# FFN step order per layer, and the scheduling of the start-up work that runs beside the first weight loads

A Trainium2 kernel in Tile, reviewed for correctness before it was run.

## The reference

~~~python
import jax, jax.numpy as jnp
from jax import lax
import numpy as np
D_MODEL = 2048
BATCH = 1
SEQ = 256
DEPTH = 1
CHUNK = 64
N_MEM = 256
HG_WIDTH = D_MODEL // 2
HG_KDIM = 128
HG_HEADS = HG_WIDTH // HG_KDIM
HG_VDIM = HG_WIDTH // HG_HEADS
LRU_WIDTH = D_MODEL // 2
LRU_BLOCKS = 8
LRU_BLOCK = LRU_WIDTH // LRU_BLOCKS
CONV_WIDTH = 4
LRU_C = 8.0
XA_HEADS = 4
XA_HEAD_DIM = D_MODEL // XA_HEADS
D_FF = 256 * ((8 * D_MODEL // 3 + 255) // 256)
N_BRANCH = 2
IN_COLS = 4 * HG_WIDTH + 2 * LRU_WIDTH + N_BRANCH * D_MODEL
EPS = 1e-6
kernel_name = 'hybrid_hgrn2_rglru_gated_merge_macaron'
def rms_norm(x, g):
    xf = x.astype(jnp.float32)
    y = xf * lax.rsqrt(jnp.mean(xf * xf, axis=-1, keepdims=True) + EPS)
    return (y * g.astype(jnp.float32)).astype(x.dtype)
def swiglu(h, w_up, w_down):
    gate, up = jnp.split(h @ w_up, 2, axis=-1)
    return (jax.nn.silu(gate) * up) @ w_down
def hgrn2_chunked(q, f_logit, v, lb):
    B, S, H, K = q.shape
    V = v.shape[-1]
    nc = S // CHUNK
    qf = jax.nn.silu(q.astype(jnp.float32))
    f = lb + (1.0 - lb) * jax.nn.sigmoid(f_logit.astype(jnp.float32))
    log_f = jnp.log(f)
    k = 1.0 - f
    vf = v.astype(jnp.float32)
    def to_chunks(t):
        return t.reshape(B, nc, CHUNK, H, t.shape[-1]).transpose(1, 0, 3, 2, 4)
    tri = jnp.tril(jnp.ones((CHUNK, CHUNK), dtype=bool))
    def step(state, inp):
        qc, kc, vc, gc = inp
        b = jnp.cumsum(gc, axis=2)
        o_inter = jnp.einsum('bhtk,bhkv->bhtv', qc * jnp.exp(b), state)
        rel = b[:, :, :, None, :] - b[:, :, None, :, :]
        decay = jnp.where(tri[None, None, :, :, None], jnp.exp(jnp.minimum(rel, 0.0)), 0.0)
        scores = jnp.einsum('bhtk,bhsk,bhtsk->bhts', qc, kc, decay)
        o_intra = jnp.einsum('bhts,bhsv->bhtv', scores, vc)
        b_last = b[:, :, -1, :]
        k_dec = kc * jnp.exp(b_last[:, :, None, :] - b)
        state = jnp.exp(b_last)[..., None] * state + jnp.einsum('bhsk,bhsv->bhkv', k_dec, vc)
        return state, o_inter + o_intra
    state0 = jnp.zeros((B, H, K, V), jnp.float32)
    _, o = lax.scan(step, state0, (to_chunks(qf), to_chunks(k), to_chunks(vf), to_chunks(log_f)))
    return o.transpose(1, 0, 3, 2, 4).reshape(B, S, H, V)
def rglru_branch(xb, gate, conv_w, conv_b, wa, ba, wx, bx, lam):
    B, S, W = xb.shape
    xp = jnp.pad(xb, ((0, 0), (CONV_WIDTH - 1, 0), (0, 0)))
    xc = conv_b
    for j in range(CONV_WIDTH):
        xc = xc + xp[:, CONV_WIDTH - 1 - j:CONV_WIDTH - 1 - j + S, :] * conv_w[j]
    blocks = xc.reshape(B, S, LRU_BLOCKS, LRU_BLOCK)
    r = jax.nn.sigmoid((jnp.einsum('bsnh,nhk->bsnk', blocks, wa).reshape(B, S, W) + ba).astype(jnp.float32))
    i = jax.nn.sigmoid((jnp.einsum('bsnh,nhk->bsnk', blocks, wx).reshape(B, S, W) + bx).astype(jnp.float32))
    log_a = LRU_C * r * jax.nn.log_sigmoid(lam.astype(jnp.float32))
    a = jnp.exp(log_a)
    mult = jnp.sqrt(-jnp.expm1(2.0 * log_a))
    mult = jnp.where((jnp.arange(S) == 0)[None, :, None], 1.0, mult)
    u = xc.astype(jnp.float32) * i * mult
    def combine(c1, c2):
        a1, b1 = c1
        a2, b2 = c2
        return (a1 * a2, a2 * b1 + b2)
    _, h = lax.associative_scan(combine, (a, u), axis=1)
    return (h * jax.nn.gelu(gate.astype(jnp.float32))).astype(xb.dtype)
def cross_attention(h, m, wq, wkv, wo):
    B, S, D = h.shape
    M = m.shape[1]
    q = (h @ wq).reshape(B, S, XA_HEADS, XA_HEAD_DIM)
    k, v = jnp.split(m @ wkv, 2, axis=-1)
    k = k.reshape(B, M, XA_HEADS, XA_HEAD_DIM)
    v = v.reshape(B, M, XA_HEADS, XA_HEAD_DIM)
    s = jnp.einsum('bshd,bmhd->bhsm', q, k).astype(jnp.float32) * (XA_HEAD_DIM ** -0.5)
    p = jax.nn.softmax(s, axis=-1).astype(v.dtype)
    o = jnp.einsum('bhsm,bmhd->bshd', p, v).reshape(B, S, D)
    return o @ wo
def setup_inputs(seed: int = 0) -> dict:
    key = jax.random.key(seed)
    ks = jax.random.split(key, 32)
    f32 = jnp.float32
    def nrm(k, shape, fan_in):
        return jax.random.normal(k, shape, f32) * (fan_in ** -0.5)
    def gain(k, shape):
        return 1.0 + 0.05 * jax.random.normal(k, shape, f32)
    def bias(k, shape):
        return 0.01 * jax.random.normal(k, shape, f32)
    u = jax.random.uniform(ks[16], (DEPTH, LRU_WIDTH), f32, minval=0.9, maxval=0.999)
    p = u ** (1.0 / LRU_C)
    lam = jnp.log(p) - jnp.log1p(-p)
    return {
        'x': jax.random.normal(ks[0], (BATCH, SEQ, D_MODEL), f32),
        'mem': jax.random.normal(ks[1], (BATCH, N_MEM, D_MODEL), f32),
        'ffn1_norm': gain(ks[2], (DEPTH, D_MODEL)),
        'ffn1_w_up': nrm(ks[3], (DEPTH, D_MODEL, 2 * D_FF), D_MODEL),
        'ffn1_w_down': nrm(ks[4], (DEPTH, D_FF, D_MODEL), D_FF),
        'mix_norm': gain(ks[5], (DEPTH, D_MODEL)),
        'w_in': nrm(ks[6], (DEPTH, D_MODEL, IN_COLS), D_MODEL),
        'b_gate': bias(ks[7], (DEPTH, N_BRANCH, D_MODEL)),
        'hgrn_lb_logits': 0.5 * jax.random.normal(ks[8], (DEPTH + 1, HG_WIDTH), f32),
        'hgrn_norm': gain(ks[9], (DEPTH, HG_WIDTH)),
        'conv_w': 0.5 * jax.random.normal(ks[10], (DEPTH, CONV_WIDTH, LRU_WIDTH), f32),
        'conv_b': bias(ks[11], (DEPTH, LRU_WIDTH)),
        'lru_wa': nrm(ks[12], (DEPTH, LRU_BLOCKS, LRU_BLOCK, LRU_BLOCK), LRU_BLOCK),
        'lru_ba': bias(ks[13], (DEPTH, LRU_WIDTH)),
        'lru_wx': nrm(ks[14], (DEPTH, LRU_BLOCKS, LRU_BLOCK, LRU_BLOCK), LRU_BLOCK),
        'lru_bx': bias(ks[15], (DEPTH, LRU_WIDTH)),
        'lru_lambda': lam,
        'w_branch_a': nrm(ks[17], (DEPTH, HG_WIDTH, D_MODEL), HG_WIDTH),
        'w_branch_b': nrm(ks[18], (DEPTH, LRU_WIDTH, D_MODEL), LRU_WIDTH),
        'w_out': nrm(ks[19], (DEPTH, D_MODEL, D_MODEL), D_MODEL),
        'xattn_norm': gain(ks[20], (DEPTH, D_MODEL)),
        'mem_norm': gain(ks[21], (DEPTH, D_MODEL)),
        'xattn_wq': nrm(ks[22], (DEPTH, D_MODEL, D_MODEL), D_MODEL),
        'xattn_wkv': nrm(ks[23], (DEPTH, D_MODEL, 2 * D_MODEL), D_MODEL),
        'xattn_wo': nrm(ks[24], (DEPTH, D_MODEL, D_MODEL), D_MODEL),
        'ffn2_norm': gain(ks[25], (DEPTH, D_MODEL)),
        'ffn2_w_up': nrm(ks[26], (DEPTH, D_MODEL, 2 * D_FF), D_MODEL),
        'ffn2_w_down': nrm(ks[27], (DEPTH, D_FF, D_MODEL), D_FF),
        'final_norm': gain(ks[28], (D_MODEL,)),
    }
def reference(x, mem, ffn1_norm, ffn1_w_up, ffn1_w_down, mix_norm, w_in, b_gate,
              hgrn_lb_logits, hgrn_norm, conv_w, conv_b, lru_wa, lru_ba, lru_wx, lru_bx,
              lru_lambda, w_branch_a, w_branch_b, w_out, xattn_norm, mem_norm, xattn_wq,
              xattn_wkv, xattn_wo, ffn2_norm, ffn2_w_up, ffn2_w_down, final_norm):
    B, S, D = x.shape
    lb_table = jnp.cumsum(jax.nn.softmax(hgrn_lb_logits.astype(jnp.float32), axis=0), axis=0)
    splits = [HG_WIDTH, 2 * HG_WIDTH, 3 * HG_WIDTH, 4 * HG_WIDTH,
              4 * HG_WIDTH + LRU_WIDTH, 4 * HG_WIDTH + 2 * LRU_WIDTH]
    for l in range(DEPTH):
        x = x + 0.5 * swiglu(rms_norm(x, ffn1_norm[l]), ffn1_w_up[l], ffn1_w_down[l])
        h = rms_norm(x, mix_norm[l])
        proj = h @ w_in[l]
        q_a, f_a, i_a, g_a, x_b, gate_b, gates = jnp.split(proj, splits, axis=-1)
        lb = lb_table[l].reshape(HG_HEADS, HG_KDIM)
        o_a = hgrn2_chunked(q_a.reshape(B, S, HG_HEADS, HG_KDIM),
                            f_a.reshape(B, S, HG_HEADS, HG_KDIM),
                            i_a.reshape(B, S, HG_HEADS, HG_VDIM), lb)
        o_a = rms_norm(o_a, hgrn_norm[l].reshape(HG_HEADS, HG_VDIM))
        y_a = (o_a.reshape(B, S, HG_WIDTH) * jax.nn.silu(g_a.astype(jnp.float32))).astype(x.dtype)
        y_b = rglru_branch(x_b, gate_b, conv_w[l], conv_b[l], lru_wa[l], lru_ba[l],
                           lru_wx[l], lru_bx[l], lru_lambda[l])
        g = jax.nn.sigmoid(gates.reshape(B, S, N_BRANCH, D) + b_gate[l])
        merged = g[:, :, 0, :] * (y_a @ w_branch_a[l]) + g[:, :, 1, :] * (y_b @ w_branch_b[l])
        x = x + merged @ w_out[l]
        x = x + cross_attention(rms_norm(x, xattn_norm[l]), rms_norm(mem, mem_norm[l]),
                                xattn_wq[l], xattn_wkv[l], xattn_wo[l])
        x = x + 0.5 * swiglu(rms_norm(x, ffn2_norm[l]), ffn2_w_up[l], ffn2_w_down[l])
    return rms_norm(x, final_norm)
_drawn_inputs = setup_inputs
def setup_inputs(seed=0):
    import zlib
    import numpy as np
    out = dict(_drawn_inputs(seed))
    spreads = {}
    factors = {'b_gate': 8.0,
     'hgrn_lb_logits': 3.172,
     'hgrn_norm': 3.807,
     'conv_b': 4.334,
     'lru_ba': 22.843,
     'lru_bx': 8.0,
     'xattn_norm': 8.0,
     'mem_norm': 8.0,
     'ffn2_norm': 2.937}
    for name, (base, spread) in spreads.items():
        noise = np.random.default_rng([zlib.crc32(name.encode()), seed]).standard_normal(out[name].shape)
        drawn = base * np.exp(spread * noise) if base else spread * noise
        out[name] = __import__('jax').numpy.asarray(drawn.astype(out[name].dtype))
    for name, factor in factors.items():
        out[name] = (out[name] * factor).astype(out[name].dtype)
    return out
~~~

## The kernel before

This version passed the check below.

Parts that the change does not touch are left out, as marked.

~~~python
from contextlib import ExitStack, contextmanager
from itertools import count
import concourse.bass as bass
import concourse.tile as tile
from concourse import mybir
from concourse._compat import with_exitstack
F32 = mybir.dt.float32
F32R = mybir.dt.float32r
ACT = mybir.ActivationFunctionType
ALU = mybir.AluOpType
P = 128
T = 256
D = 2048
KT = D // P
DFF = 5632
FT = DFF // P
NU = DFF // 256
NB = FT // 4
FAST = 12
EPS = 1e-6
HEADS = 4
HD = D // HEADS
LEVELS = [1, 2, 4, 8, 16, 32, 64]
BACC = {"dynamic_dma_scratch_size": 1024}
VEC = {}
_at = 0
for _name, _n in [
    ("ffn1_norm", 16), ("mix_norm", 16), ("xattn_norm", 16), ("mem_norm", 16),
    ("ffn2_norm", 16), ("hgrn_norm", 8), ("lb0", 8), ("lb1", 8), ("lam", 8), ("conv_w", 32),
    ("conv_b", 8), ("ba", 8), ("bx", 8),
    ("ident", P), ("masks", 64 * 5),
]:
    VEC[_name] = (_at, _n)
    _at += _n
NVEC = _at
PAD = 16
def ffn_order(fast):
    left = {"fast": fast, "up": NU - fast}
    begun = {"fast": None, "up": None}
    out, ended, down = [], [], []
    names = count()
    blocks = seen = 0
    def step(kind):
        if begun[kind] is None:
            begun[kind] = [next(names), 0]
            left[kind] -= 1
        g, i = begun[kind]
        out.append((kind, g, i))
        begun[kind] = [g, i + 1]
        if i == 3:
            ended.append(g)
            begun[kind] = None
    total = 4 * (NU + NB)
    while len(out) < total:
        fasts = sum(e[0] == "fast" for e in out)
        more = left["fast"] or begun["fast"]
        if more and fasts * (total - 12) < 4 * fast * (len(out) - 3):
            step("fast")
            continue
        if not down and not begun["up"]:
            ready = seen // 2 - blocks
            if ready >= 2 or (ready and not left["up"] and not more):
                n = min(2, ready)
                down = [("down", blocks, n, c, b) for c in range(4) for b in range(blocks, blocks + n)]
                blocks += n
        seen = len(ended)
        if down:
            out.append(down.pop(0))
        elif left["up"] or begun["up"]:
            step("up")
        elif more:
            step("fast")
    number = {g: i for i, g in enumerate(ended)}
    return [(e[0], number[e[1]], e[2]) if e[0] != "down" else e for e in out]
@with_exitstack
def block_kernel(ctx: ExitStack, tc: tile.TileContext, xT, xin, memT, vec, gfin, bgate, lruw, wu1, wd1, win, wv,
                 wg, wab, wout, wq, wk, wvm, wo, wu2, wd2, out_):
    nc = tc.nc
    pe, dve, act, sp = nc.tensor, nc.vector, nc.scalar, nc.sync
    def pool(name, bufs, **kw):
        return ctx.enter_context(tc.tile_pool(name=name, bufs=bufs, **kw))
    const = pool("const", 1)
    rawp = pool("raw", 3)
    hp = pool("h", 3)
    lp = pool("l", 3)
    slots = pool("slots", 24)
    small = pool("small", 2)
    psum = pool("psum", 8, space=bass.MemoryType.PSUM)
    scoped = {}
    @contextmanager
    def scope(**pools):
        with ExitStack() as inner:
            for name, bufs in pools.items():
                scoped[name] = inner.enter_context(tc.tile_pool(name=name, bufs=bufs, reuse_waits="tile"))
            yield
            scoped.clear()
    def slot(dt=F32, name="slot"):
        return slots.tile([P, 1024], dt, name=name, tag="slot")
    def t1(name="t1"):
        return scoped["tmp"].tile([P, T], F32, name=name, tag="t1")
    def bank(name="acc"):
        return psum.tile([P, 512], F32, name=name, tag="acc")
    vt = const.tile([P, NVEC], F32, name="vt")
    small_n = VEC["ident"][0]
    sp.dma_start(vt[:, :small_n], vec[:, :small_n])
    def col(name, i=0, n=1):
        a = VEC[name][0] + i
        return vt[:, a:a + n]
    ones = const.tile([P, P], F32, name="ones")
    dve.memset(ones, 1.0)
    warm = bank("warm")
    for _ in range(12):
        pe.matmul(warm[:, :P], ones, ones, start=True, stop=True)
    eps = const.tile([P, 1], F32, name="eps")
    act.activation(eps, ones[:, :1], ACT.Copy, scale=EPS)
    xt = [const.tile([P, 4 * T], F32, name=f"x{q}") for q in range(4)]
    x = [xt[k // 4][:, (k % 4) * T:(k % 4 + 1) * T] for k in range(KT)]
    ident = col("ident", 0, P)
    def split(h, l, raw):
        act.activation(h, raw, ACT.Copy)
        dve.tensor_tensor(out=l, in0=raw, in1=h.bitcast(F32), op=ALU.subtract)
    def split_tiles():
        return hp.tile([P, 2048], F32R, name="h", tag="h"), lp.tile([P, 2048], F32R, name="l", tag="l")
    plan, ahead = [], []
    order = ffn_order(FAST)
    def plan_ffn(name, wu, wd):
        for e in order:
            src = wd[e[4], e[3]] if e[0] == "down" else wu[e[1], e[2]]
            plan.append(((name,) + e, src, e[0] == "fast"))
    def plan_columns(name, w, which):
        plan.extend(((name, i), w[i], False) for i in which)
    def plan_rows(name, w, g):
        plan.extend(((name, g, kq), w[g, kq], False) for kq in range(w.shape[1]))
    plan_ffn("ffn1", wu1, wd1)
    for hf in range(2):
        for base in (8, 0):
            plan_columns("in", win, range(base + hf * 4, base + hf * 4 + 4))
        plan_rows("v", wv, hf)
        plan_columns("in", win, range(16 + hf * 4, 20 + hf * 4))
    for hf in range(2):
        for base in (24, 32):
            plan_columns("in", win, range(base + hf * 4, base + hf * 4 + 4))
    for name, w, n in (("gate", wg, 8), ("ab", wab, 8), ("out", wout, 4)):
        for g in range(n):
            plan_rows(name, w, g)
    plan_columns("q", wq, range(KT))
    plan_columns("k", wk, range(KT))
    for name, w in (("mv", wvm), ("o", wo)):
        for g in range(4):
            plan_rows(name, w, g)
    plan_ffn("ffn2", wu2, wd2)
    head = []
    planned = count()
    def weights(*key):
        while plan and len(ahead) < 2:
            i = next(planned)
            if i < len(head):
                head[i]()
            k, src, fast = plan.pop(0)
            ahead.append((k, prepare(src, fast, 4 if i == 0 else 1)))
        k, w = ahead.pop(0)
        assert k == key, (k, key)
        return w
    def prepare(src, fast, cuts=1):
        raw = rawp.tile([P, 2048], F32, name="raw", tag="raw")
        n = 2048 // cuts
        if not fast:
            h, l = split_tiles()
            for a in range(0, 2048, n):
                sp.dma_start(raw[:, a:a + n], src[:, a:a + n])
                split(h[:, a:a + n], l[:, a:a + n], raw[:, a:a + n])
            return h, l
        sp.dma_start(raw, src)
        td = scoped["td"].tile([P, 2048], F32, name="td", tag="td")
        bv, tv = (v.rearrange("p (i j n) -> p i j n", i=2, j=4) for v in (raw, td))
        dve.tensor_tensor(out=tv[:, :, :2], in0=bv[:, :, :1].broadcast_to([P, 2, 2, T]), in1=bv[:, :, 1:3],
                          op=ALU.subtract)
        dve.tensor_tensor(out=tv[:, :, 2], in0=bv[:, :, 2], in1=tv[:, :, 0], op=ALU.subtract)
        dve.tensor_tensor(out=tv[:, :, 3], in0=bv[:, :, 3], in1=tv[:, :, 2], op=ALU.subtract)
        out = []
        for i in range(2):
            h, l = split_tiles()
            split(h[:, :768], l[:, :768], raw[:, i * 1024 + 256:(i + 1) * 1024])
            split(h[:, 768:1792], l[:, 768:1792], td[:, i * 1024:(i + 1) * 1024])
            out.append((h, l))
        return out
    def product(xs, w, late=()):
        acc = bank()
        h, l = w
        for k in range(KT):
            if k == KT - 4:
                flush(late)
            pe.matmul(acc, h[:, k * P:(k + 1) * P], xs[k], start=k == 0, stop=False)
            pe.matmul(acc[:, :T], l[:, k * P:(k + 1) * P], xs[k][:, :T], start=False, stop=k == KT - 1)
        return acc
    def rows_product(accs, xs, w, k0, first, last):
        h, l = w
        for j in range(4):
            x = xs[k0 + j]
            for t in range(2):
                a, b = x[:, t * P:][:, :P], x[:, T + t * P:][:, :P]
                hj, lj = (v[:, j * 512:(j + 1) * 512] for v in (h, l))
                pe.matmul(accs[t], a, hj, start=first and j == 0, stop=False)
                pe.matmul(accs[t], b, hj, start=False, stop=False)
                pe.matmul(accs[t], a, lj, start=False, stop=last and j == 3)
    def flush(late):
        while late:
            late.pop(0)()
    def summed(acc, out=None, by=None):
        lo = t1("lo")
        act.activation(lo, acc[:, T:], ACT.Copy)
        out = t1("sum") if out is None else out
        dve.tensor_tensor(out=out, in0=acc[:, :T], in1=lo, op=ALU.add)
        if by is not None:
            dve.tensor_tensor(out=out, in0=out, in1=by, op=ALU.mult)
        return out
    class Operands:
        def __init__(self):
            self.tiles = []
            self.cur = None
        def new(self):
            if len(self.tiles) % 2 == 0:
                self.cur = slot(F32R, "ops")
            t = self.cur[:, (len(self.tiles) % 2) * 512:][:, :512]
            self.tiles.append(t)
            return t
        def add(self, src, gain=None):
            t = self.new()
            if gain is None:
                act.activation(t[:, :T], src, ACT.Copy)
                dve.tensor_tensor(out=t[:, T:], in0=src, in1=t[:, :T].bitcast(F32), op=ALU.subtract)
            else:
                act.activation(t[:, :T], src, ACT.Copy, scale=gain)
                dve.scalar_tensor_tensor(out=t[:, T:], in0=src, scalar=gain, in1=t[:, :T].bitcast(F32),
                                         op0=ALU.mult, op1=ALU.subtract)
            return t
        def add_two(self, acc):
            a = self.new()
            self.new()
            ov = self.cur.rearrange("p (z s c) -> p z s c", z=2, s=2)
            av = acc.rearrange("p (z c) -> p z c", z=2)
            act.activation(ov[:, :, 0], av, ACT.Copy)
            dve.tensor_tensor(out=ov[:, :, 1], in0=av, in1=ov[:, :, 0].bitcast(F32), op=ALU.subtract)
    class Squares:
        def __init__(self):
            self.ss = None
        def add(self, src):
            if self.ss is None:
                self.ss = small.tile([P, T], F32, name="ss", tag="ss")
                act.activation(self.ss, src, ACT.Square)
            else:
                s = t1("sq")
                act.activation(s, src, ACT.Square)
                dve.tensor_tensor(out=self.ss, in0=self.ss, in1=s, op=ALU.add)
        def rstd(self):
# ... lines 256 to 259 left out
            r = small.tile([P, T], F32, name="rstd", tag="rstd", bufs=3)
            dve.reciprocal(out=r, in_=std)
            return r
        def rstd_tokens(self):
# ... lines 264 to 266 left out
            std = small.tile([P, 2], F32, name="stdt", tag="stdt")
            act.activation(std, acc[:, :2], ACT.Sqrt, bias=eps, scale=1.0 / D)
            r = small.tile([P, 2], F32, name="rtok", tag="rtok")
            dve.reciprocal(out=r, in_=std)
            return r
    FFN_POOLS = dict(td=1, ev=1, hd=2, tmp=4)
    class TokenSquares:
        def __init__(self):
            self.ss = small.tile([P, 8 + PAD], F32, name="sst", tag="sst")[:, :8]
        def add(self, c):
            for t in range(2):
                name = "hd" if "hd" in scoped else "tmp2"
                junk = scoped[name].tile([P, 512], F32, name="junk", tag=name)
                act.activation(junk, xt[c][:, t * 512:(t + 1) * 512], ACT.Square,
                               accum_out=self.ss[:, t * 4 + c:t * 4 + c + 1])
        def rstd_tokens(self):
            std = small.tile([P, 2], F32, name="stdt", tag="stdt")
            dve.tensor_reduce(out=std, in_=self.ss.rearrange("p (t c) -> p t c", t=2), axis=mybir.AxisListType.X,
                              op=ALU.add)
            act.activation(std, std, ACT.Sqrt, bias=eps, scale=1.0 / D)
            r = small.tile([P, 2], F32, name="rtok", tag="rtok")
            dve.reciprocal(out=r, in_=std)
            return r
    def by_feature(r):
        diag = t1("diag")
        for t in range(2):
            dve.tensor_scalar(out=diag[:, t * P:(t + 1) * P], in0=ident, scalar1=r[:, t:t + 1], scalar2=None,
                              op0=ALU.mult)
        acc = bank()
        pe.matmul(acc[:, :T], ones, diag, start=True, stop=True)
        o = small.tile([P, T], F32, name="rstd", tag="rstd", bufs=3)
        act.activation(o, acc[:, :T], ACT.Copy)
        return o
    def turned(tile, n=2):
        accs = [bank(), bank()]
        for m in range(4):
            for t in range(2):
                pe.transpose(accs[m // 2][:, m % 2 * T + t * P:][:, :P], tile[:, t * 512 + m * P:][:, :P], ident)
        return accs
    def normed(ops, c, gain):
        accs = turned(xt[c])
        for m in range(4):
            ops.add(accs[m // 2][:, m % 2 * T:][:, :T], col(gain, 4 * c + m))
    def operand_pairs(src, gain, q):
        out = []
        xg = slot(name="xg")
        for i in range(2):
            g = xg[:, i * 512:(i + 1) * 512]
            for z in range(2):
                act.activation(g[:, z * T:][:, :T], src[i][:, z * T:(z + 1) * T], ACT.Copy,
                               scale=col(gain, 4 * q + 2 * i + z))
            h = slot(F32R, "xh")
            l = slot(F32R, "xl") if FAST else h[:, 512:]
            split(h[:, :512], l[:, :512], g)
            out.append((h, l))
        def fast():
            sums = slot(name="xs")
            for i, (h, l) in enumerate(out):
                a = [xg[:, i * 512 + j * P:][:, :P] for j in range(4)]
                s = [sums[:, i * 512 + j * P:][:, :P] for j in range(4)]
                for o, x, y, op in ((s[0], a[1], a[3], ALU.add), (s[1], s[0], a[0], ALU.subtract),
                                    (s[2], a[1], a[0], ALU.subtract), (s[3], a[2], s[1], ALU.subtract)):
                    dve.tensor_tensor(out=o, in0=x, in1=y, op=op)
                split(h[:, 512:], l[:, 512:], sums[:, i * 512:(i + 1) * 512])
        return out, fast if FAST else lambda: None
    def three(acc, a, b, ca, cb, n, start, stop):
        (ah, al), (bh, bl) = a, b
        ah, al = ah[:, ca:ca + P], al[:, ca:ca + P]
        bh, bl = bh[:, cb:cb + n], bl[:, cb:cb + n]
        first = pe.matmul(acc, ah, bh, start=start, stop=False)
        pe.matmul(acc, al, bh, start=False, stop=False)
        return first, pe.matmul(acc, ah, bl, start=False, stop=stop)
    SEVEN = [(2, 2, 0, 0), (5, 5, 0, 1), (6, 4, 3, 0), (0, 0, 2, 0), (4, 3, 2, 1), (7, 1, 1, 1), (3, 6, 1, 0)]
    in_order = mybir.DependencyInfo(mybir.DependencyClass.NoSync, mybir.DependencyReason.DATA)
    def ffn(name, pairs, sq, then, begin=()):
        hids = {}
        accs = {}
        late = []
        rstd = None
        def activate(g, gate, up):
            nonlocal rstd
            if rstd is None:
                rstd = sq.rstd_tokens()
            hid = scoped["hd"].tile([P, 512], F32, name="hid", tag="hd")
            for t in range(2):
                sg = t1("sg")
                act.activation(sg, gate[t], ACT.Silu, scale=rstd[:, t:t + 1])
                dve.scalar_tensor_tensor(out=hid[:, t * T:(t + 1) * T], in0=up[t], scalar=rstd[:, t:t + 1], in1=sg,
                                         op0=ALU.mult, op1=ALU.mult)
            late.append((2, lambda: turn(g, hid)))
        def turn(g, hid):
            acc = bank()
            for z in range(2):
                for t in range(2):
                    pe.transpose(acc[:, z * T + t * P:][:, :P], hid[:, t * T + z * P:][:, :P], ident)
            o = slot(F32R, "hidop")
            ov = o.rearrange("p (z s c) -> p z s c", z=2, s=2)
            av = acc.rearrange("p (z c) -> p z c", z=2)
            act.activation(ov[:, :, 0], av, ACT.Copy)
            dve.tensor_tensor(out=ov[:, :, 1], in0=av, in1=ov[:, :, 0].bitcast(F32), op=ALU.subtract)
            hids[g] = o
        def tick(flush=False):
            for i in range(len(late)):
                n, f = late.pop(0)
                if n > 1 and not flush:
                    late.append((n - 1, f))
                else:
                    f()
        for e in order:
            w = weights(name, *e)
            kind = e[0]
            if kind == "down" and any(2 * e[4] + i not in hids for i in range(2)):
                tick(True)
            if kind == "fast":
                g, piece = e[1:]
                if piece == 0:
                    accs[g] = [bank() for _ in range(4)]
                bk = accs[g]
                for i in range(2):
                    p = 2 * piece + i
                    for j, (a, b, n, half) in enumerate(SEVEN):
                        begins = p == 0 and all(o[2] != n for o in SEVEN[:j])
                        ends = p == 7 and all(o[2] != n for o in SEVEN[j + 1:])
                        m = three(bk[n][:, half * T:(half + 1) * T], pairs[p], w[i], a * P, b * T, T, begins, ends)
                        if j:
                            tc.add_manual_dep(m[0].ins, last.ins.name, in_order, reason="same bank")
                        last = m[1]
                if piece == 3:
                    c = t1("c")
                    act.activation(c, bk[2][:, :T], ACT.Copy)
                    ev = scoped["ev"].tile([P, 1280], F32, name="ev", tag="ev")
                    two = lambda v: v.rearrange("p (i n) -> p i n", i=2)
                    dve.tensor_tensor(out=two(ev[:, :512]), in0=two(bk[0]), in1=c[:, None, :].broadcast_to([P, 2, T]),
                                      op=ALU.add)
                    dve.tensor_tensor(out=ev[:, 512:768], in0=bk[3][:, :T], in1=ev[:, 256:512], op=ALU.add)
                    dve.tensor_tensor(out=two(ev[:, 768:]), in0=bk[2][:, None, T:].broadcast_to([P, 2, T]),
                                      in1=two(ev[:, 256:768]), op=ALU.add)
                    dve.tensor_tensor(out=ev[:, 512:1024], in0=bk[1], in1=ev[:, 512:1024], op=ALU.add)
                    activate(g, (ev[:, :T], ev[:, 512:768]), (ev[:, 768:1024], ev[:, 1024:]))
            elif kind == "up":
                g, piece = e[1:]
                if piece == 0:
                    accs[g] = [bank(), bank()]
                for k in range(4):
                    a = pairs[2 * piece + k // 2]
                    for t in range(2):
                        three(accs[g][t], a, w, k % 2 * T + t * P, k * 512, 512, piece + k == 0, piece + k == 6)
                if piece == 3:
                    activate(g, [b[:, T:] for b in accs[g]], [b[:, :T] for b in accs[g]])
            else:
                first, n, c, block = e[1:]
                if block == first:
                    accs["down"] = [bank(), bank()]
                for k in range(4):
                    o = hids[2 * block + k // 2]
                    a = o[:, k % 2 * 512:][:, :512]
                    for t in range(2):
                        three(accs["down"][t], (a[:, :T], a[:, T:]), w, t * P, k * 512, 512,
                              block == first and k == 0, block == first + n - 1 and k == 3)
                if block == first + n - 1:
                    for t in range(2):
                        o = xt[c][:, t * 512:(t + 1) * 512]
                        dve.scalar_tensor_tensor(out=o, in0=accs["down"][t], scalar=0.5, in1=o, op0=ALU.mult,
                                                 op1=ALU.add)
                    if block == NB - 1:
                        then(c)
            flush(begin)
            tick()
    pairs1, sq1 = [], TokenSquares()
    fast1 = []
    def head_x(q):
        src = slot(name="xf")
        n = 512 if q == 0 else 1024
        for a in range(0, 1024, n):
            sp.dma_start(src[:, a:a + n], xT[:, q * 1024 + a:][:, :n])
        new, fast = operand_pairs((src[:, :512], src[:, 512:]), "ffn1_norm", q)
        pairs1.extend(new)
        fast1.append(fast)
    def head_rest():
        sp.dma_start(vt[:, small_n:NVEC], vec[:, small_n:])
        for c in range(4):
            for t in range(2):
                sp.dma_start(xt[c][:, t * 512:(t + 1) * 512], xin[t * P:(t + 1) * P, c * 512:(c + 1) * 512])
            sq1.add(c)
        for f in fast1:
            f()
    head += [lambda q=q: head_x(q) for q in range(4)] + [head_rest]
    par = const.tile([P, 96], F32, name="par")
    lb, oml, c8, nc8 = (par[:, i * 8:(i + 1) * 8] for i in range(4))
    w = [par[:, 32 + i * 8:40 + i * 8] for i in range(8)]
    def parameters():
        l0, l1, lam = col("lb0", 0, 8), col("lb1", 0, 8), col("lam", 0, 8)
        dve.tensor_tensor(out=w[0], in0=l0, in1=l1, op=ALU.max)
        dve.tensor_tensor(out=w[1], in0=l0, in1=w[0], op=ALU.subtract)
        dve.tensor_tensor(out=w[2], in0=l1, in1=w[0], op=ALU.subtract)
        act.activation(w[1], w[1], ACT.Exp)
        act.activation(w[2], w[2], ACT.Exp)
        dve.tensor_tensor(out=w[2], in0=w[1], in1=w[2], op=ALU.add)
        dve.reciprocal(out=w[2], in_=w[2])
        dve.tensor_tensor(out=lb, in0=w[1], in1=w[2], op=ALU.mult)
        dve.tensor_scalar(out=oml, in0=lb, scalar1=-1.0, scalar2=1.0, op0=ALU.mult, op1=ALU.add)
        act.activation(w[3], lam, ACT.Abs)
        act.activation(w[3], w[3], ACT.Exp, scale=-1.0)
        dve.tensor_scalar(out=w[4], in0=w[3], scalar1=2.0, scalar2=None, op0=ALU.add)
        dve.reciprocal(out=w[4], in_=w[4])
        dve.tensor_tensor(out=w[4], in0=w[3], in1=w[4], op=ALU.mult)
        dve.tensor_tensor(out=w[5], in0=w[4], in1=w[4], op=ALU.mult)
        dve.tensor_scalar(out=w[6], in0=w[5], scalar1=1.0 / 19, scalar2=None, op0=ALU.mult)
        for k in range(8, 0, -1):
            dve.scalar_tensor_tensor(out=w[6], in0=w[6], scalar=1.0 / (2 * k + 1), in1=w[5],
                                     op0=ALU.add, op1=ALU.mult)
        dve.scalar_tensor_tensor(out=w[6], in0=w[6], scalar=1.0, in1=w[4], op0=ALU.add, op1=ALU.mult)
        dve.tensor_scalar(out=w[7], in0=lam, scalar1=0.0, scalar2=None, op0=ALU.min)
        dve.scalar_tensor_tensor(out=w[7], in0=w[6], scalar=-2.0, in1=w[7], op0=ALU.mult, op1=ALU.add)
        dve.tensor_scalar(out=c8, in0=w[7], scalar1=8.0, scalar2=None, op0=ALU.mult)
        dve.tensor_scalar(out=nc8, in0=w[7], scalar1=-8.0, scalar2=None, op0=ALU.mult)
    xs2, sq2 = Operands(), TokenSquares()
    late2 = []
    def to_mix(c):
        if c == 0:
            parameters()
        sq2.add(c)
        if c < 3:
            normed(xs2, c, "mix_norm")
        else:
            late2.append(lambda: normed(xs2, c, "mix_norm"))
    with scope(**FFN_POOLS):
        ffn("ffn1", pairs1, sq1, to_mix)
    middle = ExitStack()
    middle.enter_context(scope(tmp=8, tmp2=2, scores=1, extra=2))
    xs = xs2.tiles
    side = []
    def pump(n):
        while n > 0 and side:
            try:
                next(side[0])
                n -= 1
            except StopIteration:
                side.pop(0)
    def heads(t):
        return t.rearrange("p (h t) -> p h t", h=4)
    Q, F, G, XB, GB = ({} for _ in range(5))
    v = [scoped["extra"].tile([P, 1024], F32, name=f"v{t}", tag="extra") for t in range(2)]
    rs = {}
    def proj(i):
        acc = product(xs, weights("in", i), late2)
        if not rs:
            rs["t"] = sq2.rstd_tokens()
            rs["f"] = by_feature(rs["t"])
        return acc
    def unit_silu(to, base, i):
        hf, h = divmod(i, 4)
        if h == 0:
            to[hf] = slot(name="silu")
        s = summed(proj(base + i), by=rs["f"])
        o = heads(to[hf])[:, h]
        act.activation(o, s, ACT.Sigmoid)
        dve.tensor_tensor(out=o, in0=o, in1=s, op=ALU.mult)
    def unit_f(i):
        hf, h = divmod(i, 4)
        if h == 0:
            F[hf] = slot(name="f")
        s = summed(proj(8 + i), by=rs["f"])
        o = heads(F[hf])[:, h]
        act.activation(s, s, ACT.Sigmoid)
        dve.tensor_scalar(out=o, in0=s, scalar1=oml[:, i:i + 1], scalar2=lb[:, i:i + 1], op0=ALU.mult, op1=ALU.add)
    def unit_plain(to, base, i):
        hf, h = divmod(i, 4)
        if h == 0:
            to[hf] = slot(name="plain")
        summed(proj(base + i), out=heads(to[hf])[:, h], by=rs["f"])
    vacc = {}
    def unit_v(g, kq):
        if kq == 0:
            vacc[g] = [bank(), bank()]
        rows_product(vacc[g], xs, weights("v", g, kq), 4 * kq, kq == 0, kq == 3)
        if kq == 3:
# ... lines 544 to 546 left out
    def unit_gate(g, kq):
        if kq == 0:
            vacc["gate", g] = [bank(), bank()]
            if g % 2 == 0:
                vacc["bias"] = slot(name="bgate")
                sp.dma_start(vacc["bias"], bgate[:, g * 512:(g + 2) * 512])
        accs = vacc["gate", g]
        rows_product(accs, xs, weights("gate", g, kq), 4 * kq, kq == 0, kq == 3)
# ... lines 555 to 560 left out
    Y = {}
    def hgrn(hf):
# ... lines 563 to 566 left out
        S = scoped["scores"].tile([P, 3 * 512], F32, name="S", tag="S")
# ... lines 568 to 581 left out
        for li, n in enumerate(LEVELS):
            acc = bank()
            if n >= 32:
# ... lines 585 to 594 left out
                yield
            for g in range(2 if n < 32 else 0):
                for h in range(4):
                    i = g * 4 + h
                    r = qv[:, h, g * P:(g + 1) * P].rearrange("p (j two n) -> p j two n", two=2, n=n)[:, :, 1]
                    pe.matmul(acc[:, i * 64:(i + 1) * 64], kv[:, h, g * P:(g + 1) * P], r, start=True, stop=True)
            if n < 32:
                part = scoped["tmp2"].tile([P, 512], F32, name="part", tag="part")
# ... lines 603 to 625 left out
        for pair in range(2):
            os, squares = [], []
            for z in range(2):
# ... lines 629 to 632 left out
                pe.matmul(o[:, P:T], v[1][:, c:c + P], Sv[:, 1, h, :], start=False, stop=True)
                os.append(o)
                s = t1("osq")
                act.activation(s, o[:, :T], ACT.Square)
                squares.append(s)
            yield
            ss = bank()
            for z in range(2):
                pe.matmul(ss[:, z * T:(z + 1) * T], ones, squares[z], start=True, stop=True)
            std = scoped["tmp2"].tile([P, 512], F32, name="ostd", tag="part")
# ... lines 643 to 653 left out
    def lru(hf):
        xb = heads(XB[hf])
        xc, r, i, a = slot(name="xc"), slot(name="r"), slot(name="i"), slot(name="a")
        lw = slot(name="lw")
        sp.dma_start(lw, lruw[:, hf * 1024:(hf + 1) * 1024])
        for n in range(4):
            b = hf * 4 + n
# ... lines 661 to 694 left out
    for hf in range(2):
        units += [lambda i=i: unit_f(i) for i in range(hf * 4, hf * 4 + 4)]
        units += [lambda i=i: unit_silu(Q, 0, i) for i in range(hf * 4, hf * 4 + 4)]
        units += [lambda hf=hf, kq=kq: unit_v(hf, kq) for kq in range(4)]
        units += [lambda i=i: unit_silu(G, 16, i) for i in range(hf * 4, hf * 4 + 4)]
        units += [lambda hf=hf: side.append(hgrn(hf))]
    for hf in range(2):
        units += [lambda i=i: unit_plain(XB, 24, i) for i in range(hf * 4, hf * 4 + 4)]
        units += [lambda i=i: unit_plain(GB, 32, i) for i in range(hf * 4, hf * 4 + 4)]
        units += [lambda hf=hf: side.append(lru(hf))]
    for g in range(8):
        units += [lambda g=g, kq=kq: unit_gate(g, kq) for kq in range(4)]
    for u in units:
        u()
# ... lines 709 to 716 left out
    def merge(c, accs):
# ... lines 718 to 724 left out
        def turn():
            for acc in turned(m):
                merged.add_two(acc)
        late.append(turn)
    accs = []
    for g in range(8):
        accs.append([bank(), bank()])
        for kq in range(2):
            rows_product(accs[-1], ys.tiles[8 * (g % 2):], weights("ab", g, kq), 4 * kq, kq == 0, kq == 1)
# ... lines 734 to 737 left out
    def to_residual(c, accs):
        for t in range(2):
            o = xt[c][:, t * 512:(t + 1) * 512]
            dve.tensor_tensor(out=o, in0=accs[t], in1=o, op=ALU.add)
    xs3, sq3 = Operands(), TokenSquares()
    for c in range(4):
# ... lines 744 to 748 left out
        sq3.add(c)
        late.append(lambda c=c: normed(xs3, c, "xattn_norm"))
    qs = Operands()
    ms, sqm = Operands(), Squares()
    for m in range(KT):
# ... lines 754 to 758 left out
        if m % 4 == 0:
            mt = slot(name="mem")
            sp.dma_start(mt, memT[:, m * T:(m + 4) * T])
        mk = heads(mt)[:, m % 4]
        ms.add(mk, col("mem_norm", m))
# ... lines 764 to 771 left out
    def scores(h):
        p = slot(name="p")
        pv = p.rearrange("p (t m) -> p t m", t=4)
        for t in range(2):
# ... lines 776 to 782 left out
            st = small.tile([P, 4], F32, name="st", tag="st", bufs=4)
# ... lines 784 to 802 left out
    for g in range(4):
# ... lines 804 to 807 left out
        for t in range(2):
            s = slot(F32R, "vs")
            f = scoped["tmp2"].tile([P, 512], F32, name="vf", tag="part")
# ... lines 811 to 826 left out
    def to_ffn(c):
        new, fast = operand_pairs(turned(xt[c]), "ffn2_norm", c)
        pairs2.extend(new)
        fast()
    for c in range(4):
        accs = [bank(), bank()]
# ... lines 833 to 836 left out
        sq4.add(c)
        late.append(lambda c=c: to_ffn(c))
    middle.close()
    sq5 = TokenSquares()
    gains = []
    def to_out(c):
        if c % 2 == 0:
            gains.append(slot(name="gfin"))
            sp.dma_start(gains[-1], gfin[:, c * 512:c * 512 + 1024])
        g = gains[c // 2][:, c % 2 * 512:][:, :512]
        sq5.add(c)
        for t in range(2):
            o = xt[c][:, t * 512:(t + 1) * 512]
            dve.tensor_tensor(out=o, in0=o, in1=g, op=ALU.mult)
        if c == 2:
            root = small.tile([P, 1], F32, name="root", tag="root")
            act.activation(root, xt[c][:, :1], ACT.Abs)
            act.activation(root, root, ACT.Sqrt)
    with scope(**FFN_POOLS):
        ffn("ffn2", pairs2, sq4, to_out, late)
        r = sq5.rstd_tokens()
        for c in range(4):
            for t in range(2):
                o = xt[c][:, t * 512:(t + 1) * 512]
                if c == 3 or (c == 2 and t):
                    act.activation(o, o, ACT.Copy, scale=r[:, t:t + 1])
                else:
                    dve.tensor_scalar(out=o, in0=o, scalar1=r[:, t:t + 1], scalar2=None, op0=ALU.mult)
                sp.dma_start(out_[t * P:(t + 1) * P, c * 512:(c + 1) * 512], o)
def _layout(inputs):
    import numpy as np
# ... lines 868 to 885 left out
    def vector(t):
        return t.reshape(-1, P).T
    vec = np.zeros((P, NVEC), np.float32)
    def put(name, t):
        at, n = VEC[name]
        vec[:, at:at + n] = t
    for name in ("ffn1_norm", "mix_norm", "xattn_norm", "mem_norm", "ffn2_norm", "hgrn_norm", "conv_w", "conv_b"):
        put(name, vector(a[name][0]))
# ... lines 894 to 909 left out
    return {
        "xT": features(a["x"]), "xin": np.ascontiguousarray(a["x"][0]), "memT": features(a["mem"]), "vec": vec,
        "gfin": np.ascontiguousarray(np.broadcast_to(a["final_norm"], (P, D))),
        "bgate": bgate,
# ... lines 914 to 920 left out
def kernel(**inputs):
# ... lines 922 to 926 left out
    args = [
        nc.dram_tensor(n, t.shape, mybir.dt.from_np(t.dtype), kind="ExternalInput").ap() for n, t in arrays.items()
    ]
    args.append(nc.dram_tensor("out", (T, D), F32, kind="ExternalOutput").ap())
    with tile.TileContext(nc) as tc:
        block_kernel(tc, *args)
    r = run_bass_kernel_spmd(nc, [arrays], core_ids=[0])
# ... lines 934 to 937 left out
~~~

## The change

The start of the first FFN is made smoother. The first four weight pieces, each with its quarter of the transposed input, are issued in a fixed order on the sync, scalar and vector engines, with every weight load cut into four. The remaining start-up work (second half of the constants, the token-major residual with its sums of squares, the operand sums for the seven-product scheme) is spread over the next four pieces instead of sitting in one lump. The first FFN starts its seven-product groups later, after eight ordinary pieces, while the second FFN keeps its old order.

~~~diff
--- before.py
+++ after.py
@@ -33,9 +33,9 @@
     VEC[_name] = (_at, _n)
     _at += _n
 NVEC = _at
 PAD = 16
-def ffn_order(fast):
+def ffn_order(fast, begin):
     left = {"fast": fast, "up": NU - fast}
     begun = {"fast": None, "up": None}
     out, ended, down = [], [], []
     names = count()
@@ -53,9 +53,9 @@
     total = 4 * (NU + NB)
     while len(out) < total:
         fasts = sum(e[0] == "fast" for e in out)
         more = left["fast"] or begun["fast"]
-        if more and fasts * (total - 12) < 4 * fast * (len(out) - 3):
+        if more and fasts * (total - begin - 9) < 4 * fast * (len(out) - begin):
             step("fast")
             continue
         if not down and not begun["up"]:
             ready = seen // 2 - blocks
@@ -121,11 +121,11 @@
         dve.tensor_tensor(out=l, in0=raw, in1=h.bitcast(F32), op=ALU.subtract)
     def split_tiles():
         return hp.tile([P, 2048], F32R, name="h", tag="h"), lp.tile([P, 2048], F32R, name="l", tag="l")
     plan, ahead = [], []
-    order = ffn_order(FAST)
+    orders = {"ffn1": ffn_order(FAST, 7), "ffn2": ffn_order(FAST, 3)}
     def plan_ffn(name, wu, wd):
-        for e in order:
+        for e in orders[name]:
             src = wd[e[4], e[3]] if e[0] == "down" else wu[e[1], e[2]]
             plan.append(((name,) + e, src, e[0] == "fast"))
     def plan_columns(name, w, which):
         plan.extend(((name, i), w[i], False) for i in which)
@@ -153,12 +153,17 @@
     planned = count()
     def weights(*key):
         while plan and len(ahead) < 2:
             i = next(planned)
+            k, src, fast = plan.pop(0)
+            if i < 4:
+                with tc.manual_schedule(engines={sp.engine, act.engine, dve.engine}):
+                    head[i]()
+                    ahead.append((k, prepare(src, fast, 4)))
+                continue
             if i < len(head):
                 head[i]()
-            k, src, fast = plan.pop(0)
-            ahead.append((k, prepare(src, fast, 4 if i == 0 else 1)))
+            ahead.append((k, prepare(src, fast)))
         k, w = ahead.pop(0)
         assert k == key, (k, key)
         return w
     def prepare(src, fast, cuts=1):
@@ -371,9 +376,9 @@
                 if n > 1 and not flush:
                     late.append((n - 1, f))
                 else:
                     f()
-        for e in order:
+        for e in orders[name]:
             w = weights(name, *e)
             kind = e[0]
             if kind == "down" and any(2 * e[4] + i not in hids for i in range(2)):
                 tick(True)
@@ -441,17 +446,20 @@
             sp.dma_start(src[:, a:a + n], xT[:, q * 1024 + a:][:, :n])
         new, fast = operand_pairs((src[:, :512], src[:, 512:]), "ffn1_norm", q)
         pairs1.extend(new)
         fast1.append(fast)
-    def head_rest():
-        sp.dma_start(vt[:, small_n:NVEC], vec[:, small_n:])
-        for c in range(4):
-            for t in range(2):
-                sp.dma_start(xt[c][:, t * 512:(t + 1) * 512], xin[t * P:(t + 1) * P, c * 512:(c + 1) * 512])
-            sq1.add(c)
-        for f in fast1:
-            f()
-    head += [lambda q=q: head_x(q) for q in range(4)] + [head_rest]
+    def head_rest(i):
+        if i == 0:
+            sp.dma_start(vt[:, small_n:NVEC], vec[:, small_n:])
+        if i < 2:
+            for c in (2 * i, 2 * i + 1):
+                for t in range(2):
+                    sp.dma_start(xt[c][:, t * 512:(t + 1) * 512], xin[t * P:(t + 1) * P, c * 512:(c + 1) * 512])
+                sq1.add(c)
+        else:
+            for f in fast1[2 * i - 4:2 * i - 2]:
+                f()
+    head += [lambda q=q: head_x(q) for q in range(4)] + [lambda i=i: head_rest(i) for i in range(4)]
     par = const.tile([P, 96], F32, name="par")
     lb, oml, c8, nc8 = (par[:, i * 8:(i + 1) * 8] for i in range(4))
     w = [par[:, 32 + i * 8:40 + i * 8] for i in range(8)]
     def parameters():
~~~

## The check

The check is the build for the chip, then a run in the instruction-level simulator with its race detector on. The run must end, and the outputs must be finite and agree with the reference within bounds. The ways it can end:

A. it passes
B. a data race: two accesses to the same memory (SBUF, PSUM or DRAM) that nothing orders, a PSUM bank conflict among them
C. a semaphore race: a wait that different increments can meet, or an increment or clear that is not ordered with a wait and can change what the wait sees
D. deadlock or hang: instructions wait on each other for ever, whether the build finds the cycle, the simulator stops, or the run times out
E. NaN or inf turns up in an output or on the way
F. wrong values: finite, but they differ from the reference by more than the check allows
G. a read of memory that was never written or still holds another tile's data, or an access out of bounds
H. the build refuses the kernel: no space, an operand or instruction that the hardware rules do not allow, or a check of the builder such as low-precision accumulation
I. the chip stops the program with an error

## The review, before the run

**Step order.** `total` is 4 * (22 + 11) = 132.
- With `begin=3` the test is the old one: `total - 12` and `len(out) - 3`. The second FFN is unchanged.
- With `begin=7` the test is `fasts * 116 < 48 * (len(out) - 7)`. It is false up to length 7 and true at length 8.
- `order[0..3]` is therefore one "up" group, `order[4..7]` a second, and `order[8]` the first "fast" piece.
- All 48 fast pieces are out by length 123, as before. `plan_ffn` and the loop in `ffn` both read `orders[name]`, so the key assertion holds.

**Which trip runs which head.** `weights` fills `ahead` to two.
- Call 0 prepares items 0 and 1. After that, call n prepares item n+1.
- `head[4]` (`head_rest(0)`) runs in call 3, `head[5]` in call 4, `head[6]` in call 5 and `head[7]` in call 6.

**Fast operands.** `head_rest(2)` and `head_rest(3)` write `h[:, 512:]` and `l[:, 512:]` in calls 5 and 6. The first reader is `order[8]`. Safe, and the reason for `begin=7`.

**Input pairs.** Piece p reads `pairs[2p]` and `pairs[2p+1]`, appended by `head_x(p)` at or before call p. Safe.

**`ident` and late constants.** These load in `head_rest(0)`, call 3. The first transpose is in `turn`, two ticks after the first `activate`. Safe.

**Sums of squares.** This is the place that deserves the least trust.
- `TokenSquares.ss` is a fresh tile with no memset. `add(c)` writes only columns `t * 4 + c`, through `accum_out=self.ss[:, t * 4 + c:t * 4 + c + 1]`.
- The old `head_rest` called `sq1.add(c)` for all four c in call 3. The new one adds c = 0 and 1 in call 3, and c = 2 and 3 only in call 4.
- The reader is in call 3. `order[3]` is ("up", 0, 3), so `if piece == 3:` calls `activate` at once.
- There `if rstd is None: rstd = sq.rstd_tokens()` runs immediately. Only `turn` is deferred through `late`.
- `rstd_tokens` reduces `self.ss.rearrange("p (t c) -> p t c", t=2)`, which is all eight columns. At that point columns 0, 1, 4 and 5 are written; 2, 3, 6 and 7 are not.
- Dependencies follow code order, so the later `sq1.add(2)` and `sq1.add(3)` become writes that wait for this read. The scheduler cannot move them ahead of it.
- This is the first "sst" tile in a pool that lives for the whole kernel, so nothing else has written those bytes. The simulator holds NaN there.
- `rstd` is cached for the whole FFN. The NaN would scale every `Silu` and every `hid`, and no later trip repairs it.

**Slots.** Each `head_x` takes six (xf, xg, two xh, two xl), so four take exactly 24. The four xf are released after the scaled copies. The two-at-a-time `xs` tiles and one `hidop` bring the count to at most 23. No deadlock.

**`raw`, `h`, `l`.** With three buffers each, item 3 needs item 0's slots. Item 0's splits and matmuls precede it in code and depend on nothing later, so the fixed order on three engines closes no cycle.

**`hd`.** There are two buffers. The four junk tiles of call 4 share with the live `hid`, whose reader is a PE transpose that needs no junk tile. Safe.

**PSUM.** Four fast banks, two up banks and one for `turn` make seven of eight. The "same bank" edges are untouched.

**Numerics.** Cutting items 1 to 3 into four changes only the granularity of the split.

The remaining doubt is the label. The cause is a read of columns never written; the symptom is NaN in the same reduce.

Chances: A 3, B 1, C 1, D 3, E 34, F 2, G 53, H 3, I 0.

Forecast: G

## The result

The version read memory that it had not written, or went out of bounds.

~~~text
RuntimeError: Attempt to read data for sbuf tensor sst_99 (id: 13) accessed memory that's partially uninitialized
~~~

## The repair

A later version passed the same check. Against the failing version:

~~~diff
--- before.py
+++ after.py
@@ -1,10 +1,10 @@
-from contextlib import ExitStack, contextmanager
+from contextlib import ExitStack, contextmanager, nullcontext
 from itertools import count
 import concourse.bass as bass
 import concourse.tile as tile
 from concourse import mybir
 from concourse._compat import with_exitstack
 F32 = mybir.dt.float32
 F32R = mybir.dt.float32r
 ACT = mybir.ActivationFunctionType
 ALU = mybir.AluOpType
@@ -149,26 +149,22 @@
         for g in range(4):
             plan_rows(name, w, g)
     plan_ffn("ffn2", wu2, wd2)
     head = []
     planned = count()
     def weights(*key):
         while plan and len(ahead) < 2:
             i = next(planned)
             k, src, fast = plan.pop(0)
-            if i < 4:
-                with tc.manual_schedule(engines={sp.engine, act.engine, dve.engine}):
+            with tc.manual_schedule(engines={sp.engine, act.engine, dve.engine}) if i < 5 else nullcontext():
+                if i < len(head):
                     head[i]()
-                    ahead.append((k, prepare(src, fast, 4)))
-                continue
-            if i < len(head):
-                head[i]()
-            ahead.append((k, prepare(src, fast)))
+                ahead.append((k, prepare(src, fast, 4 if i < 4 else 1)))
         k, w = ahead.pop(0)
         assert k == key, (k, key)
         return w
     def prepare(src, fast, cuts=1):
         raw = rawp.tile([P, 2048], F32, name="raw", tag="raw")
         n = 2048 // cuts
         if not fast:
             h, l = split_tiles()
             for a in range(0, 2048, n):
@@ -441,30 +437,28 @@
     fast1 = []
     def head_x(q):
         src = slot(name="xf")
         n = 512 if q == 0 else 1024
         for a in range(0, 1024, n):
             sp.dma_start(src[:, a:a + n], xT[:, q * 1024 + a:][:, :n])
         new, fast = operand_pairs((src[:, :512], src[:, 512:]), "ffn1_norm", q)
         pairs1.extend(new)
         fast1.append(fast)
-    def head_rest(i):
-        if i == 0:
-            sp.dma_start(vt[:, small_n:NVEC], vec[:, small_n:])
-        if i < 2:
-            for c in (2 * i, 2 * i + 1):
-                for t in range(2):
-                    sp.dma_start(xt[c][:, t * 512:(t + 1) * 512], xin[t * P:(t + 1) * P, c * 512:(c + 1) * 512])
-                sq1.add(c)
-        else:
-            for f in fast1[2 * i - 4:2 * i - 2]:
-                f()
-    head += [lambda q=q: head_x(q) for q in range(4)] + [lambda i=i: head_rest(i) for i in range(4)]
+    def head_residual():
+        sp.dma_start(vt[:, small_n:NVEC], vec[:, small_n:])
+        for c in range(4):
+            for t in range(2):
+                sp.dma_start(xt[c][:, t * 512:(t + 1) * 512], xin[t * P:(t + 1) * P, c * 512:(c + 1) * 512])
+            sq1.add(c)
+    def head_fast(i):
+        for f in fast1[2 * i:2 * i + 2]:
+            f()
+    head += [lambda q=q: head_x(q) for q in range(4)] + [head_residual] + [lambda i=i: head_fast(i) for i in range(2)]
     par = const.tile([P, 96], F32, name="par")
     lb, oml, c8, nc8 = (par[:, i * 8:(i + 1) * 8] for i in range(4))
     w = [par[:, 32 + i * 8:40 + i * 8] for i in range(8)]
     def parameters():
         l0, l1, lam = col("lb0", 0, 8), col("lb1", 0, 8), col("lam", 0, 8)
         dve.tensor_tensor(out=w[0], in0=l0, in1=l1, op=ALU.max)
         dve.tensor_tensor(out=w[1], in0=l0, in1=w[0], op=ALU.subtract)
         dve.tensor_tensor(out=w[2], in0=l1, in1=w[0], op=ALU.subtract)
         act.activation(w[1], w[1], ACT.Exp)
~~~

## Which parts matter

Each of these was run through the same check:

- only the part of the repair at lines 1 to 1 (from `from contextlib import ExitStack, contextmanager`) of the failing version: read memory that it had not written, or went out of bounds, as before
- only the part of the repair at lines 450 to 461 (from `def head_rest(i):`) of the failing version: passed the check

## Why

The fault is the split of the sums of squares over two start-up items, while their reader stayed where it was.

In the failing version `head_rest(i)` ran `for c in (2 * i, 2 * i + 1):` with `sq1.add(c)` inside. `head_rest(0)` therefore covered c = 0 and 1, and `head_rest(1)` covered c = 2 and 3.

Counting calls of `weights` from zero: call 0 fills `ahead` with items 0 and 1 and pops one, so call n prepares item n+1. `head` holds four `head_x` entries first, so `head_rest(0)` is item 4, in call 3, and `head_rest(1)` is item 5, in call 4.

The reader sits in call 3. With `begin=7` the first four steps are one ordinary group, so `order[3]` is ("up", 0, 3). Its `if piece == 3:` calls `activate`. That function runs `if rstd is None:` and `rstd = sq.rstd_tokens()` at once; only `turn` is put off through `late`.

`rstd_tokens` reduces all eight columns of `ss`. `add(c)` writes only column `t * 4 + c` for t = 0 and 1, so columns 0, 1, 4 and 5 were written and columns 2, 3, 6 and 7 were not. The tool's words are "sbuf tensor sst_99" and "partially uninitialized". The `sst` part is the name given in `TokenSquares`, and "partially" fits four written columns of eight. The `add` calls of call 4 come later in code order, so on the same tile they are ordered behind the read and cannot supply the columns.

The version before had the same reader in the same call. Its `head_rest` was one entry, item 4, that looped `for c in range(4):`, so all eight columns were written before the reduce.

The repair restores that. `head_residual` loads all of `xin` and calls `sq1.add(c)` for every c as item 4, and `head_fast` takes the operand sums as items 5 and 6. Those are calls 4 and 5, still before the first "fast" step, `order[8]`. This cures the fault, since every column is written before it is read. A memset of `ss` would only remove the read of unwritten bytes, because the sum would still cover half the features (not run).

The runs of parts decide it. The part from `def head_rest(i):` alone passed. The import line alone failed as before. The rest of the repair, the new body of `weights` with `if i < 5 else nullcontext()`, is not needed for this check. That body without the new start-up functions was not run; read from the code, it keeps the faulty order.

The message names neither the instruction nor the columns. The five `TokenSquares` share the name, but `sq1` is the only one whose `add` calls the passing part changes.

## On a chip

The harm would be real: the reduce would add whatever bytes lay in four unwritten columns, and the one cached `rstd` would scale every group of the first FFN, so even if those bytes were zero the sum would cover only half the features. This rests on the code; nothing shown says what unwritten SBUF holds on a chip, and no chip run is shown.

## The review in hindsight

The review found the fault and chose the right letter. The deciding step was to number the calls of `weights` against the heads ("call n prepares item n+1") and set that beside the call in which the sums are consumed, noting that `rstd_tokens()` "runs immediately. Only `turn` is deferred through `late`." It then listed the columns, "2, 3, 6 and 7 are not", and used code order on the tile to rule out that the scheduler would bring the later adds forward.

It kept 34 on E because a NaN in the same reduce would be the symptom of the same cause. The tool refused the read itself, so the finding came as G. The spaces it closed elsewhere (`ident`, the fast operands, slots) agree with the run in which only the start-up functions were changed: that version passed with `begin=7` and the first four pieces still under `manual_schedule`. There the operand sums run one call earlier, and all the junk tiles of `sq1` are made before the first `hid`, so that run does not try the review's argument about `hd`.

## What to carry to other kernels

When a lump of start-up work is spread over several trips, list each result it produces and find the first trip that consumes that result; a partial sum needs all its contributions written before that consumer. Number the trips of producer and consumer on one scale, including any prefetch offset, and check whether the consumer runs at once or is deferred. A fresh tile that is not cleared and is filled column by column through `accum_out` has unwritten columns until the last contribution, and a reduce over the whole width reads them.
